# A change to a kernel

A Trainium2 kernel in raw Bass. Each change is traced through the code before it is run; then its result is given, and at the end why.

## The inputs

From the reference program:

~~~python
D_MODEL = 1024
BATCH = 1
SEQ = 256
DEPTH = 2
GRID_W = 64
CTX_LEN = 256
MIX_WIDTH = D_MODEL
A_WIDTH = MIX_WIDTH // 2
B_WIDTH = MIX_WIDTH - A_WIDTH
SHORT_CONV_W = 3
CONFORMER_CONV_W = 31
AB_IN = 3 * A_WIDTH + 2 * B_WIDTH
C_HEAD_DIM = 64
C_V_DIM = 2 * C_HEAD_DIM
C_HEADS = (MIX_WIDTH // 2) // C_V_DIM
C_QK = C_HEADS * 2 * C_HEAD_DIM
C_V = C_HEADS * C_V_DIM
HY_WIDTH = MIX_WIDTH - C_V
CD_IN = 2 * C_QK + C_V + 3 * HY_WIDTH
Q_BLOCK = 128
ROPE_THETA = 10000.0
HY_BANDS = 16
HY_EMB = 2 * HY_BANDS + 1
HY_ORDER = 64
HY_MIN_DECAY = math.log(1e-2) / 1.5
HY_MAX_DECAY = math.log(1e-2) / 0.3
N_EXPERTS = 16
EXPERT_FF = 1024
EC_CAPACITY = 2
NORM_EPS = 1e-6
SUBLN_EPS = 1e-5
NA_HEADS = 8
NA_HEAD_DIM = 64
NA_WIN_ROWS = 8
NA_WIN_COLS = 16
NA_QCOL_BLOCK = NA_WIN_COLS
NA_KCOL_BLOCK = 2 * NA_WIN_COLS
SW_HEADS = 8
SW_KV_HEADS = 2
SW_HEAD_DIM = 64
SW_WINDOW = 128
SW_BLOCK = 128
REL_BUCKETS = 32
REL_MAX_DIST = 128
D_FF = 2816
N_BRANCHES = 2
EPS = 1e-6
NEG = -1e30
def setup_inputs(seed=0):
    out = dict(first_inputs(seed))
    for name, value in second_inputs(seed + 1).items():
        if name != "x":
            out[name + "_2"] = value
    return out
def setup_inputs(seed=0):
    import zlib
    import numpy as np
    out = dict(_drawn_inputs(seed))
    spreads = {}
    factors = {'conv_b_bias': 7.278,
     'ln_b_g': 2.731,
     'ln_b_b': 8.0,
     'g_q': 4.969,
     'g_k': 5.701,
     'lam_q2': 8.0,
     'lam_k2': 6.277,
     'g_subln': 3.351,
     'hf_b1': 3.569,
     'hf_freq': 4.902,
     'hf_b2': 2.731,
     'mix_norm_2': 3.719,
     'b_gate_2': 8.0,
     'na_q_norm_2': 8.0,
     'na_k_norm_2': 8.0,
     'na_rpb_2': 4.141,
     'sw_q_norm_2': 8.0,
     'sw_k_norm_2': 8.0,
     'sw_sink_2': 8.0,
     't5_rel_table_2': 8.0}
    for name, (base, spread) in spreads.items():
        noise = np.random.default_rng([zlib.crc32(name.encode()), seed]).standard_normal(out[name].shape)
        drawn = base * np.exp(spread * noise) if base else spread * noise
        out[name] = jnp.asarray(drawn.astype(out[name].dtype))
    for name, factor in factors.items():
        out[name] = (out[name] * factor).astype(out[name].dtype)
    return out
~~~

## The kernel

This version passes the check below. Parts that the changes do not touch are left out, as marked.

~~~python
import math
import numpy as np
import concourse.bass as bass
from concourse import mybir
F32 = mybir.dt.float32
ACT = mybir.ActivationFunctionType
ALU = mybir.AluOpType
AX = mybir.AxisListType
P = 128
D = 1024
KB = D // P
T = 256
NS = 2
TT = T // P
AW = 512
JB = AW // P
HEADS = 4
NE, CAP = 16, 32
EG = 4
# ... lines 20 to 22 left out
GRID = 64
ROWS = T // GRID
NA_H, SW_H, DH = 8, 8, 64
# ... lines 26 to 29 left out
TWO_PI = 2.0 * math.pi
ROUND = 1.5 * 2.0 ** 23
SLOTS, SLOT = 14, 2048
# ... lines 33 to 35 left out
def columns(*names):
    at, out = 0, {}
    for name, n in names:
        out[name] = (at, n)
        at += n
# ... lines 41 to 54 stand in the diff
    return np.ascontiguousarray(v.reshape(-1, P).T)
def padded(v):
    out = np.zeros((P, v.shape[1]), np.float32)
    out[:v.shape[0]] = v
    return out
def twice(v):
    return np.concatenate([v, v]).reshape(P, 1)
def pack_vectors(a):
# ... lines 63 to 69 stand in the diff
    col["w_router"] = a["w_router"].reshape(2, KB, P, NE).transpose(2, 0, 1, 3).reshape(P, -1)
    return np.ascontiguousarray(np.concatenate([col[n] for n in VEC], axis=1))
def pack_layer_vectors(a):
    lots = []
    for l in range(LAYERS):
        col = {n: blocks(a[n + "_2"][l]) for n in ("ffn1_norm", "mix_norm", "ffn2_norm", "b_gate")}
        col |= {n: twice(a[n + "_2"][l]) for n in ("na_q_norm", "na_k_norm", "sw_q_norm", "sw_k_norm")}
        lots.append(np.concatenate([col[n] for n in LVEC], axis=1))
    return np.ascontiguousarray(np.concatenate(lots, axis=1))
def by_rows(m):
# ... lines 80 to 91 stand in the diff
    bands = np.linspace(1e-4, 15, 16, dtype=f32)
    ang = ((f32(TWO_PI / T) * t)[:, None] * bands[None]).astype(np.float64)
    z = np.concatenate([np.linspace(0.0, 1.0, T)[:, None], np.cos(ang), -np.sin(ang)], axis=1)
    dist = np.abs(t - T // 2) / (T // 2)
    rate = np.abs(np.linspace(math.log(1e-2) / 1.5, math.log(1e-2) / 0.3, AW))
    decay = np.exp(-dist[:, None].astype(np.float64) * rate[None])
# ... lines 98 to 115 stand in the diff
    na = np.where((k % GRID >= start) & (k % GRID < start + 16), 0.0, NEG)
    rel = np.arange(2 * T) - (T - 1)
# ... lines 118 to 129 left out
    def up(self, key=None, steps=1):
        self.n += steps * self.unit
        if key is not None:
            assert key not in self.table, key
            self.table[key] = self.n
        return self.sem, steps * self.unit
    def at(self, key):
        return self.sem, 1 if self.known is None else self.known[key]
    def now(self):
        return self.sem, self.n
# ... lines 140 to 142 left out
    def wait_ge(self, sem, value):
        if value > self.seen.get(sem.name, 0):
            self.seen[sem.name] = value
            self.eng.wait_ge(sem, value)
class Box:
    pass
def chunk_plan(a):
    plan = []
    def add(name, src):
        plan.append((name, src, src.shape[0] // P))
# ... lines 153 to 194 left out
    def ada_section(l, sec):
        for q in range(KB // 2):
            add(("ada_section", l, sec, q), a["w_ada"][l, 2 * P * q:2 * P * (q + 1), D * sec:D * sec + D])
# ... lines 198 to 204 stand in the diff
    experts(1)
    def ffn(l, n):
        gate, up, down = (a[f"ffn{n}_w_{x}_2"][l] for x in ("gate", "up", "down"))
# ... lines 208 to 224 left out
AB_STEPS = (("glu", 0), ("conv", 0), ("glu", 1), ("glu", 2), ("conv", 1), ("glu", 3), ("conv", 2), ("conv", 3))
# ... lines 226 to 234 left out
FIRST_BANK, TURN_BANK = 6, 7
# ... lines 236 to 238 left out
DOWN_PLACE = (2, 3, 0, 1, 2, 3, 0, 1, 0, 2, 3)
# ... lines 240 to 272 left out
        to = out[i:i + n].reshape(P, n, SLOT)
# ... lines 274 to 276 left out
def memory(nc):
    M = Box()
# ... lines 279 to 283 left out
        part = nc.alloc_sbuf_tensor_at(name, [P, n], F32, offset=at)[:, :]
# ... lines 285 to 289 left out
        at = top[0]
        top[0] = -(-(at + 4 * math.prod(shape)) // 32) * 32
        return put(name, at, *shape)
    class Carve:
        def __init__(self, at, end):
            self.at, self.end = at, end
        def __call__(self, name, *shape):
            at = -(-self.at // 8) * 8
            self.at = at + math.prod(shape)
            assert self.at <= self.end, (name, self.at, self.end)
            return put(name, arena + 4 * at, *shape)
    M.ring = [hold(f"ring{s}", 2 * SLOT) for s in range(SLOTS // 2)]
    M.H, M.U = hold("hidden", NS, KB, T), hold("normed", NS, KB, T)
    M.vec, M.kept = hold("vectors", NVEC), hold("kept", NKEPT)
    M.lvec = hold("layer_vectors", LAYERS, NLVEC)
    M.sinks = hold("sinks", LAYERS, SW_H)
    modulation = top[0]
    M.MOD = hold("modulation", 2, 6, KB, NS)
    M.FOLD = hold("folded_gains", 2, 2, KB, NS)
    M.small = hold("small", 256)
    M.cond = M.small.rearrange("p (k m) -> p k m", k=KB)
    M.eps = hold("epsilons", 2)
    arena = top[0]
    assert arena + 4 * ARENA <= nc.sbuf_usable_end
    M.banks = [nc.alloc_psum_tensor(f"bank{b}", [P, 512], F32) for b in range(8)]
# ... lines 315 to 321 stand in the diff
    c = Carve(0, end1)
    M.ada_row, M.ada_turned = c("ada_row", 512), c("ada_turned", 2, 32)
    after_ada = c.at
    ab.sq, ab.SG = c("ab_squares", 2, 512), c("ab_sigmoid", 512)
    low = c.at
    ab.rinv, ab.mean, ab.GI = c("ab_rinv", 512), c("ab_mean", 512), c("ab_gate_in", 512)
# ... lines 328 to 332 left out
    ab.z, ab.turns, ab.arg, ab.hid = c("hf_z", T), c("hf_turns", T), c("hf_arg", T), c("hf_hidden", T)
    ab.fw1, ab.fw2, ab.fw3 = c("hf_w1", 64), c("hf_w2", 64), c("hf_w3", AW)
    ab.sum = c("ab_ln_sum", 512)
    ab.first_sq = ab.Y.rearrange("p (s i) n -> p s i n", s=NS)
    ab.ones = ab.mean[:, 0:P]
    ab.decay = ab.Y[:, JB:JB + TT, :]
    M.moe = []
    for l in range(2):
        m = Box()
        S = NS - l
        m.streams = tuple(range(S))
# ... lines 344 to 346 left out
        m.root, m.rinv = c(f"moe{l}_root", 8), c(f"moe{l}_rinv", 8)
# ... lines 348 to 355 left out
        at = -(-third.at // 8) * 8
# ... lines 357 to 363 left out
        m.AF, m.POS, m.tmp = last(f"moe{l}_affinity", TT, S * NE), last(f"moe{l}_slot", TT, S * NE), last(f"moe{l}_tmp", TT * S, NE)
# ... lines 365 to 370 left out
    chunk = lambda name, at: put(name, arena + 4 * at, SLOT)
    n = end1 - 4 * SLOT - (2 * KB * NE + 2 * NE + 16)
    M.more_ring = {0: [[chunk("ring_filter_freq", end1 + TT * 2 * T), chunk("ring_pads", -(-low // 8) * 8)],
                       [chunk("ring_z", -(-low // 8) * 8 + SLOT), chunk("ring_filter", -(-high // 8) * 8)]],
                   1: [[put("ring_low", arena + 4 * n, 2 * SLOT)], [put("ring_high", arena + 4 * (n + 2 * SLOT), 2 * SLOT)],
                       [put("ring_far", arena + 4 * end1, 2 * SLOT)],
# ... lines 377 to 383 stand in the diff
    cd.PROD, cd.GO, cd.UT = c("cd_product", JB, T), c("cd_gate_out", JB, T), c("cd_product_t", TT, AW)
# ... lines 385 to 391 stand in the diff
            M.U[:, 1].rearrange("p k t -> p (k t)").rearrange("p (b n) -> p b n", b=4)]
    m = M.moe[1]
    M.squares = {"moe0": ab.sq, "moe1": m.SG.rearrange("p (n t) -> p n t", n=2), "cd": cd.sq}
    cd.last_sq = [M.moe[0].SG, cd.sq[:, 1], cd.sq[:, 0]]
    M.squares_sum = {"moe0": ab.SG, "moe1": m.HT.rearrange("p a b -> p (a b)")[:, 0:T], "cd": cd.rinv}
# ... lines 397 to 405 left out
    y.rinv = put("late_rinv", modulation, T)
# ... lines 407 to 415 left out
    heads = y.HID.rearrange("p n t -> p (n t)")
# ... lines 417 to 423 left out
    y.by_token = [spare[:, 1024 * i:1024 * i + 1024].rearrange("p (t f) -> p t f", t=TT) for i in range(2)]
# ... lines 425 to 430 left out
    y.g8, y.stats = [M.small[:, 2 * l:2 * l + 2] for l in range(LAYERS)], M.small[:, 16:16 + 16 * 8]
    y.rinv_t, y.rinv_8 = M.small[:, 144:144 + TT], M.small[:, 146:146 + TT]
    y.head_sums, y.head_roots = ([M.small[:, at + 16 * i:at + 16 * i + 16] for i in range(2)] for at in (160, 192))
# ... lines 434 to 441 left out
CD_FIRST = KB - 3
SHIFT_BANK = (3, 1)
SUM_BANK = (5, 2)
# ... lines 445 to 451 stand in the diff
        return M.vec[:, at:at + n]
    return vec
def kept_of(M, name):
    at, n = KEPT[name]
    return M.kept[:, at:at + n]
def layer_vec_of(M, l):
    def lvec(name, i=0):
        at = LVEC[name][0] + i
# ... lines 460 to 470 left out
def flat(x):
    return x.rearrange("p n t -> p (n t)")
# ... lines 473 to 475 left out
    S = Box()
    S.tensor = Signal(nc, "tensor_done", known)
    S.scalar = Signal(nc, "scalar_done", known)
    S.vector = Signal(nc, "vector_done", known)
    S.pool = Signal(nc, "pool_done", known)
    S.chunk = Signal(nc, "chunk_free", known)
    S.landed = [Signal(nc, f"landed{s}", known, 16) for s in range(SLOTS + 12)]
    S.into = {n: Signal(nc, f"in_{n}", known, 16) for n in
              ("vectors", "kept", "x", "ctx", "filter", "decay", "dft", "middle", "idft", "layers", "late", "sw_bias", "na_bias")}
    S.distance = Signal(nc, "out_distance", known, 16)
    S.sent = Signal(nc, "out_sent", known, 16)
# ... lines 487 to 489 left out
        self.plan, self.S = plan, S
# ... lines 491 to 495 left out
        at = lambda *name: self.index[name] // 2
        come = self.come = [at("expert", 0, 0, 0, 0) + 1, at("expert", 1, 0, 0, 0) + 3]
        go = [at("expert", 0, NE // 2, 0, 0), at("gate", 0, 1, 0)]
        waiting, self.place, self.before = list(range(own)), {}, {}
        last = {}
# ... lines 501 to 512 left out
        at = i % 2
# ... lines 514 to 517 left out
        before = self.before[i // 2]
# ... lines 519 to 522 left out
    def tile(self, name):
        i = self.index[name]
        return self.slots(i, 1)[0][0].rearrange("p (k n) -> p k n", k=self.plan[i][2])
    def arrival(self, i):
        return self.S.landed[2 * self.place[i // 2] + i % 2]
    def landed(self, name):
        i = self.first[self.index[name]]
        return self.arrival(i).at(i)
    def free(self, name, n=1):
        assert self.S.chunk.n + n == self.index[name] + 1, (name, self.S.chunk.n, self.index[name])
        return self.S.chunk.up(name, n)
# ... lines 534 to 536 left out
def sync_program(nc, a, out, M, S, ring):
# ... lines 538 to 549 left out
    for i, n in transfers(ring.plan):
# ... lines 551 to 557 left out
        for piece, (to, chunks) in enumerate(ring.slots(i, n)):
            last = piece == len(ring.slots(i, n)) - 1
# ... lines 560 to 563 left out
    for p in range(KB // 2):
# ... lines 565 to 567 left out
        nc.sync.dma_start(rows, M.late.h0[:, 4 * half:4 * half + 4, P * t:P * t + P]).then_inc(*S.sent.up("out" if p == KB // 2 - 1 else None))
# ... lines 569 to 571 left out
def tensor_program(nc, M, S, ring):
# ... lines 573 to 579 stand in the diff
    def turn(o, x):
        return nc.tensor.transpose(o, x, ident[0:x.shape[0], 0:x.shape[0]])
    def ada_columns(c):
# ... lines 583 to 586 left out
        for h in range(2):
            pe.wait_ge(*ring.landed(("ada_columns", h, c)))
# ... lines 589 to 601 left out
        tiles = [ring.tile(("ada", l, pair, h, q)) for h in range(2)]
# ... lines 603 to 626 left out
    def section_turn(sec):
        _, (b, at), row, _ = section_of(M, sec)
        pe.wait_ge(*A.at(("section_row", sec)))
        for c in range(2):
            ins = turn(bank[b][:, at + P * c:at + P * c + P], row[:, P * c:P * c + P])
        ins.then_inc(*done.up(("section_turn", sec)))
# ... lines 633 to 737 left out
        def product(b, tile, half, ks=range(KB)):
# ... lines 739 to 920 left out
        last = NE // EG - 1
# ... lines 922 to 979 left out
    def mixer_cd():
        cd = M.cd
# ... lines 982 to 986 left out
        square_sums_of(cd.last_sq[2], NS, 0, True).then_inc(*done.up(("cd", "sum")))
        section_part(4, 2)
# ... lines 989 to 1051 stand in the diff
            i = CONVS.index((c, n))
            tile = ring.tile(name)
            pe.wait_ge(*ring.landed(name))
            pe.wait_ge(*(V.at(("v", 0, i)) if i < 2 else A.at(("conv",) + CONVS[i - 2])))
            for half in range(2):
                for k in range(KB):
# ... lines 1058 to 1066 stand in the diff
            pe.wait_ge(*V.at(("probs", h, qt)))
# ... lines 1068 to 1079 stand in the diff
                ins = mm(bank[5][:, 0:T], cd.V[:, kb, P * h:P * h + P], cd.PT[:, kb, :], kb == 0, kb == 3)
            ins.then_inc(*done.up(("values", h)))
        def sub_sum(h):
            pe.wait_ge(*A.at(("sub_square", h)))
            mm(bank[5][:, T:2 * T], ones, cd.Y[:, h, :], True, True).then_inc(*done.up(("sub_sum", h)))
        def product_turned():
            pe.wait_ge(*V.at(("product", 1, 1)))
            pe.wait_ge(*A.at(("exp", HEADS - 1, 3)))
# ... lines 1088 to 1096 left out
        def back_in_time(blk):
            pe.wait_ge(*V.at("filtered"))
            pe.wait_ge(*I["idft"].at("all"))
            if blk in (0, 3):
                pe.wait_ge(*A.at(("conv",) + CONVS[4 if blk == 0 else 5]))
# ... lines 1102 to 1117 stand in the diff
        short_conv(0, 1)
# ... lines 1119 to 1163 left out
        def group(tag, c, squares, between=None, after_x=None, after_z=None, after_w=None):
# ... lines 1165 to 1241 left out
        def ffn(n, squares, between=None):
# ... lines 1243 to 1318 left out
        def heads_turned(r):
            def turn_heads(c):
                what = MIX_GROUPS[c][0]
                pe.wait_ge(*V.at(("head_normed", l, what, r)))
                if r:
                    pe.wait_ge(*A.at(("head", l, what, 0)))
                else:
                    pe.wait_ge(*A.at(("head", l, MIX_GROUPS[c - 1][0], 1) if c else ("mix", l, "root")))
                for j in range(2):
                    for t in range(TT):
                        f = T * r + P * j
                        ins = turn(bank[TURN_BANK][:, T * j + P * t:T * j + P * t + P], y.by_token[c % 2][:, t, f:f + P])
                ins.then_inc(*done.up(("head_turned", l, what, r)))
            return turn_heads
# ... lines 1333 to 1450 left out
def scalar_program(nc, a, M, S, ring):
    act = Engine(nc.scalar)
    done, V, TE, I = S.scalar, S.vector, S.tensor, S.into
    vec, bank = vec_of(M), M.banks
    H, U = M.H, M.U
    MAIN, SUB = M.eps[:, 0:1], M.eps[:, 1:2]
    def load(name, dst, src, key=None):
        nc.scalar.dma_start(dst, src).then_inc(*I[name].up(key))
# ... lines 1459 to 1466 stand in the diff
    def ada_row(l, pair):
        act.wait_ge(*S.chunk.at(("ada", l, pair, 1, KB // 2 - 1)))
        nc.scalar.copy(M.ada_row, bank[ADA_BANKS[l, pair][0]][:, :]).then_inc(*done.up(("ada_row", l, pair)))
    def ada_turned(l, pair):
        act.wait_ge(*TE.at(("ada_turn", l, pair)))
        if 3 * l + pair >= 2:
            act.wait_ge(*V.at(("ada",) + divmod(3 * l + pair - 2, 3)))
        nc.scalar.copy(turned_of(M, l, pair), bank[ADA_BANKS[l, pair][1]][:, :].rearrange("p (c j m) -> p c j m", c=4, j=4)[:, :, :, 0:NS]).then_inc(*done.up(("ada_turned", l, pair)))
    def section_row(sec):
        act.wait_ge(*S.chunk.at(("ada_section", 1, sec, KB // 2 - 1)))
        b, _, row, _ = section_of(M, sec)
        nc.scalar.copy(row, bank[b][:, 0:2 * P]).then_inc(*done.up(("section_row", sec)))
    def section_turned(sec):
        act.wait_ge(*TE.at(("section_turn", sec)))
        _, (b, at), _, turned = section_of(M, sec)
        nc.scalar.copy(turned.rearrange("p (c j s) -> p c j s", c=2, j=4),
                       bank[b][:, at:at + 2 * P].rearrange("p (c j m) -> p c j m", c=2, j=4)[:, :, :, 0:NS]).then_inc(*done.up(("section_turned", sec)))
# ... lines 1484 to 1492 left out
    def mixer_ab():
# ... lines 1494 to 1511 left out
        for c in range(KB // 2):
# ... lines 1513 to 1515 left out
            nc.scalar.copy(turned[:, c], bank[7][:, P * c:P * c + P].rearrange("p (j m) -> p j m", j=4)[:, :, 0:NS]).then_inc(*done.up(("ada_column_turned", c)))
            act.wait_ge(*V.at(("fold_columns", c)))
            for k in (2 * c, 2 * c + 1):
                act.wait_ge(*V.at(("ab", "scaled", k, 1)))
                nc.scalar.activation(U[:, 1, k, :], U[:, 1, k, :], ACT.Identity, bias=M.MOD[:, 0, 0, k, 1:2],
                                     scale=M.FOLD[:, 0, 0, k, 1:2]).then_inc(*done.up(("ab", "normed", k)))
        e = EARLY["decay"][0], EARLY["dft"][0]
        load("filter", ab.fw1[0:33, :], a["hf_w1"][0])
        load("filter", ab.fw2[0:64, :], a["hf_w2"][0])
        load("filter", ab.fw3[0:64, :], a["hf_w3"][0])
# ... lines 1526 to 1533 stand in the diff
        for n, (kind, j) in enumerate(AB_STEPS):
# ... lines 1535 to 1563 left out
        to = M.squares[tag][:, k % 2] if k else M.squares_sum[tag]
# ... lines 1565 to 1567 left out
        before = k - 3 if own else k - 2
# ... lines 1569 to 1643 left out
    def mixer_cd():
        cd = M.cd
# ... lines 1646 to 1648 left out
        act.wait_ge(*TE.at(("cd", "sum")))
# ... lines 1650 to 1677 stand in the diff
            i = CONVS.index((c, n))
            act.wait_ge(*S.chunk.at(("in_cd", conv_chunk(c, n))))
            act.wait_ge(*V.at(("conv",) + CONVS[i - 1] if i else "pad_zero"))
            nc.scalar.copy(cd.pad[:, :, 1:T + 1], bank[6 + i % 2][:, :].rearrange("p (c t) -> p c t", c=2)).then_inc(*done.up(("conv", c, n)))
        def scores(h):
            for b in range(4):
                act.wait_ge(*V.at(("score_max", h, b)))
                nc.scalar.activation(cd.E[h % 2][:, b, :], bank[b][:, :], ACT.Exp, bias=cd.stats[:, h % 2, b, 0:1],
                                     accum_out=cd.stats[:, h % 2, b, 1:2]).then_inc(*done.up(("exp", h, b)))
# ... lines 1687 to 1693 stand in the diff
            nc.scalar.activation(cd.Y[:, h, :], bank[5][:, 0:T], ACT.Square).then_inc(*done.up(("sub_square", h)))
# ... lines 1695 to 1697 left out
        def product_turned():
            for t in range(TT):
                act.wait_ge(*TE.at(("product_t", t)))
                nc.scalar.copy(cd.UT[:, t, :], bank[t][:, :]).then_inc(*done.up(("product_t", t)))
# ... lines 1702 to 1778 left out
        gain = {"qa": y.g8[l][:, 0:1], "ka": layer_vec_of(M, l)("na_k_norm"), "qs": y.g8[l][:, 1:2], "ks": layer_vec_of(M, l)("sw_k_norm")}
        def head_squares(sums, to, x, first):
            for h in range(x.shape[1] // DH):
                part = slice(DH * h, DH * h + DH)
                ins = nc.scalar.activation(to[:, part], x[:, part], ACT.Square, accum_out=sums[:, first + h:first + h + 1])
                ins.then_inc(*done.up())
# ... lines 1785 to 1896 left out
def vector_program(nc, M, S, ring):
    dve = Engine(nc.vector)
    done, A, TE, I = S.vector, S.scalar, S.tensor, S.into
    v = nc.vector
# ... lines 1901 to 1908 stand in the diff
        dve.wait_ge(*A.at(key))
        v.reciprocal(x, x).then_inc(*done.up(name))
        dve.wait_ge(*done.now())
    def ada(l, pair):
# ... lines 1913 to 1919 left out
    def section(sec):
# ... lines 1921 to 1923 left out
        to = M.MOD[:, 1, sec].rearrange("p (j c) s -> p j c s", c=2)
        v.tensor_tensor(to, turned, bias, ALU.add).then_inc(*done.up(("ada", 1, 2) if sec == 4 else ("ada_late",)))
# ... lines 1926 to 1933 left out
        x, turns, hi = ab.arg[0:64, :], ab.turns[0:64, :], 6.28125
# ... lines 1935 to 2088 left out
        rinv = m.rinv[:, 0:TT * S_]
# ... lines 2090 to 2095 left out
        by_token = m.tmp.rearrange("p (t s) e -> p t (s e)", t=TT)
# ... lines 2097 to 2108 left out
        src, dst, spare = bank[5][:, 0:T], m.W1, m.W0
# ... lines 2110 to 2207 left out
    def mixer_cd():
        cd = M.cd
        for n in (1, 2):
            dve.wait_ge(*A.at(("cd", "square", CD_FIRST + n)))
# ... lines 2212 to 2218 stand in the diff
        v.reciprocal(cd.tinv, cd.root).then_inc(*done.up())
        dve.wait_ge(*done.now())
        inverse = cd.tinv.rearrange("p (t s o) -> p s t o", s=NS, o=1).broadcast_to([P, NS, TT, P])
        ident = kept_of(M, "ident").rearrange("p (s t c) -> p s t c", s=1, t=1).broadcast_to([P, NS, TT, P])
        v.tensor_tensor(cd.diag.rearrange("p (s t) c -> p s t c", s=NS), ident, inverse, ALU.mult).then_inc(*done.up(("cd", "diagonal")))
        dve.wait_ge(*TE.at(("cd", "rinv")))
        scaled("cd", 1, 0, (0, 1), bank[5][:, :])
        dve.wait_ge(*TE.at("lambda_sums"))
        v.tensor_copy(cd.lam[:, 2:4], bank[7][:, 0:2]).then_inc(*done.up("lambda_copied"))
        section(4)
# ... lines 2229 to 2248 stand in the diff
            for half in range(2):
                blk = first // P + 2 * c + half
                o = cd.gated[:, T * half:T * half + T] if dst is None else dst[:, 2 * c + half, :]
                v.tensor_scalar(o, cd.pad[:, half, 0:T], vec("conv_d", blk), None, ALU.mult).then_inc(*done.up())
# ... lines 2253 to 2259 left out
                    v.tensor_tensor(cd.PROD[:, 2 * c + half, :], cd.PROD[:, 2 * c + half, :], o, ALU.mult).then_inc(*done.up(("product", c, half)))
# ... lines 2261 to 2295 left out
        def back_in_time(blk):
            y = cd.Y[:, HEADS + blk, :]
            dve.wait_ge(*TE.at(("hyena", blk)))
            v.scalar_tensor_tensor(out=y, in0=cd.PROD[:, blk, :], scalar=vec("hf_bias", blk), in1=bank[TIME_BANK[blk]][:, 0:T], op0=ALU.mult,
# ... lines 2300 to 2330 stand in the diff
        sub_norm(0)
        probs(2)
# ... lines 2333 to 2347 left out
    def gained(l, name, ks):
# ... lines 2349 to 2351 left out
        at = LVEC[name + "_norm"][0]
        gain = M.lvec[:, l, at + ks[0]:at + ks[-1] + 1].rearrange("p (k o) -> p k o", o=1).broadcast_to([P, len(ks), T])
        v.tensor_tensor(U[:, 0, ks[0]:ks[-1] + 1, :], M.late.h0[:, ks[0]:ks[-1] + 1, :], gain, ALU.mult).then_inc(*done.up((name, l, "gained", ks[-1])))
    def quarter_gained(l, name, half, t):
        at = LVEC[name + "_norm"][0] + 4 * half
        gain = M.lvec[:, l, at:at + 4].rearrange("p (k o) -> p k o", o=1).broadcast_to([P, 4, P])
        part = lambda x: x[:, 4 * half:4 * half + 4, P * t:P * t + P]
# ... lines 2359 to 2501 left out
            def add(to, x, what, key=None):
                w = product_of(what)
                dve.wait_ge(*done.now())
                v.tensor_tensor(to, x, w, ALU.add).then_inc(*done.up(key))
# ... lines 2506 to 2651 left out
def pool_program(nc, a, M, S, ring):
    pool = Engine(nc.gpsimd)
    done, V, A, TE, I = S.pool, S.vector, S.scalar, S.tensor, S.into
    y = M.late
    def squares_added(tag, n=KB - 1):
        to = M.squares_sum[tag]
# ... lines 2658 to 2665 left out
        gate, up, tw = ring.tile(names[0]), ring.tile(names[1]), y.TW[0]
# ... lines 2667 to 2692 left out
    for l in range(LAYERS):
# ... lines 2694 to 2698 left out
        for t in range(TT):
            for h in range(0, NA_H, 2):
                mask = y.NA_MASK[:, t, :].rearrange("p (o k) -> p o k", o=1).broadcast_to([P, 2, T])
                part = y.NA_BIAS[:, h:h + 2, t, :]
# ... lines 2703 to 2706 left out
    M, S = memory(nc), signals(nc, known)
    ring = Ring(plan, M, S)
# ... lines 2709 to 2716 left out
def lay_out(inputs):
    given = {n: np.asarray(v) for n, v in inputs.items()}
# ... lines 2719 to 2721 left out
    out["x_t"] = np.ascontiguousarray(by_rows(given["x"][0].T))
# ... lines 2723 to 2729 stand in the diff
    from concourse import bacc
# ... lines 2731 to 2742 left out
~~~

## The check

Each version is built for the chip and then run in the instruction-level simulator with its race detector on. The run must end, and the outputs must be finite and agree with the reference within bounds. A version can fail by a data race, a semaphore race, a deadlock, NaN or inf, wrong values, a read of memory that it has not written, or a refusal by the build. The simulator fills memory that was never written with NaN and refuses most reads of bytes that still belong to an earlier tile.

## Change 1, to the kernel above

~~~diff
--- before.py
+++ after.py
@@ -41,14 +41,16 @@
     return out, at
 VEC, NVEC = columns(("c", KB), ("c_ctx", KB), ("b_ada", 2 * 6 * KB), ("g_mix", 2 * KB), ("g_ffn", 2 * KB),
                     ("conv_a", TAPS_A * JB), ("conv_b", TAPS_B * JB), ("conv_b_bias", JB), ("ln_b_g", JB),
-                    ("ln_b_b", JB), ("g_q", 1), ("g_k", 1), ("lam_q1", 1), ("lam_q2", 1), ("lam_k1", 1),
+                    ("ln_b_b", JB), ("g_k", 1), ("lam_q1", 1), ("lam_q2", 1), ("lam_k1", 1),
                     ("lam_k2", 1), ("g_subln", 1), ("conv_d", 3 * 3 * JB), ("hf_bias", JB), ("hf_b1", 1),
                     ("hf_freq", 1), ("hf_b2", 1), ("w_router", 2 * KB * NE))
 LVEC, NLVEC = columns(("ffn1_norm", KB), ("mix_norm", KB), ("ffn2_norm", KB), ("b_gate", 2 * KB),
                       ("na_q_norm", 1), ("na_k_norm", 1), ("sw_q_norm", 1), ("sw_k_norm", 1))
-KEPT, NKEPT = columns(("ident", P), ("ones", P), ("halves", P), ("rope_swap", P), ("slot_no", CAP))
+KEPT, NKEPT = columns(("ident", P), ("ones", P), ("slot_no", CAP))
 EARLY, NEARLY = columns(("z", T), ("decay", TT * AW), ("dft", TT * 2 * T))
-MIDDLE, NMIDDLE = columns(("cos", T), ("sin", T), ("idft", 4 * T))
+MIDDLE, NMIDDLE = columns(("rope", 2 * TT * DH), ("gains", 4 * DH), ("idft", 4 * T))
+PAIRED = [32 * q + 16 * a + f for a in range(2) for q in range(2) for f in range(16)]
+PARTNER = PAIRED[32:] + PAIRED[:32]
 LATE, NLATE = columns(("na_mask", TT * T), ("bucket", 2 * T), ("table", SW_H))
 RELS = 33
 def blocks(v):
@@ -63,7 +65,7 @@
     col = {"c": blocks(a["c"]), "c_ctx": blocks(a["c_ctx"]), "b_ada": blocks(a["b_ada"]),
            "g_mix": blocks(a["g_mix"]), "g_ffn": blocks(a["g_ffn"]), "conv_a": blocks(a["conv_a"]),
            "conv_b": blocks(a["conv_b"]), "conv_b_bias": blocks(a["conv_b_bias"]), "ln_b_g": blocks(a["ln_b_g"]),
-           "ln_b_b": blocks(a["ln_b_b"]), "g_q": twice(a["g_q"][0]), "g_k": twice(a["g_k"][0]),
+           "ln_b_b": blocks(a["ln_b_b"]), "g_k": twice(a["g_k"][0][PAIRED]),
            "g_subln": blocks(a["g_subln"]), "conv_d": blocks(a["conv_d"]), "hf_bias": blocks(a["hf_bias"])}
     for n in ("lam_q1", "lam_q2", "lam_k1", "lam_k2", "hf_b1", "hf_freq", "hf_b2"):
         col[n] = padded(a[n][0].reshape(-1, 1))
@@ -80,12 +82,8 @@
     n = m.shape[0] // P
     return m.reshape(n, P, -1).transpose(1, 0, 2).reshape(P, -1)
 def kept_constants():
-    halves = np.kron(np.eye(2), np.ones((DH, DH)))
-    swap = np.zeros((P, P))
-    for f in range(P):
-        swap[f ^ 16, f] = 1.0
     slot_no = np.tile(np.arange(1, CAP + 1), (P, 1))
-    return np.concatenate([np.eye(P), np.ones((P, P)), halves, swap, slot_no], axis=1).astype(np.float32)
+    return np.concatenate([np.eye(P), np.ones((P, P)), slot_no], axis=1).astype(np.float32)
 def early_constants():
     f32 = np.float32
     t = np.arange(T, dtype=f32)
@@ -98,18 +96,19 @@
     ph = np.pi * np.outer(np.arange(T), np.arange(T) + 0.5) / T
     dft = np.concatenate([np.cos(ph), -np.sin(ph)], axis=1)
     return np.concatenate([padded(z.T), by_rows(decay), by_rows(dft)], axis=1).astype(f32)
-def middle_constants():
+def middle_constants(g_q, g_k):
     f32 = np.float32
     inv = (f32(10000.0) ** (-np.arange(16, dtype=f32) / f32(16))).astype(f32)
     tok = np.arange(T)
     row, col = (tok // GRID).astype(f32), (tok % GRID).astype(f32)
-    f = np.arange(P) % DH
-    ang = np.where((f < 32)[:, None], row[None], col[None]).astype(f32) * inv[f % 16][:, None]
+    f = np.array(PAIRED)
+    ang = np.where((f < 32)[None], row[:, None], col[:, None]).astype(f32) * inv[f % 16][None]
     ang = ang.astype(f32).astype(np.float64)
-    cos, sin = np.cos(ang), np.sin(ang) * np.where((f % 32 < 16), -1.0, 1.0)[:, None]
+    cos, sin = np.cos(ang), np.sin(ang) * np.where((f % 32 < 16), -1.0, 1.0)[None]
+    gains = np.tile(np.concatenate([g_q[PAIRED], g_q[PARTNER], g_k[PAIRED], g_k[PARTNER]]), (P, 1))
     ph = np.pi * np.outer(np.arange(T) + 0.5, np.arange(T) + T // 2) / T
     idft = np.concatenate([np.cos(ph), -np.sin(ph)], axis=0) / T
-    return np.concatenate([cos, sin, by_rows(idft)], axis=1).astype(f32)
+    return np.concatenate([by_rows(cos), by_rows(sin), gains, by_rows(idft)], axis=1).astype(f32)
 def late_constants(table):
     q, k = np.arange(T)[:, None], np.arange(T)[None]
     start = np.clip(q % GRID - 8, 0, GRID - 16)
@@ -198,7 +197,8 @@
     experts(0)
     ada_section(1, 4)
     for c0 in (512, 768, 0, 256, 1024, 1280, *(conv_chunk(*x) for x in CONVS)):
-        add(("in_cd", c0), a["w_in_cd"][0][:, c0:c0 + 256])
+        w = a["w_in_cd"][0][:, c0:c0 + 256]
+        add(("in_cd", c0), w.reshape(D, -1, DH)[:, :, PAIRED].reshape(D, -1) if c0 < 1024 else w)
     for c in range(KB // 2):
         add(("out_cd", c), a["w_out_cd"][0][:, 256 * c:256 * c + 256])
     ada_section(1, 5)
@@ -315,7 +315,7 @@
     end1 = ARENA - NMIDDLE - 2048 - TT * 2 * T
     far = Carve(end1, ARENA)
     M.dft, M.HF = far("dft", TT, 2 * T), far("filter_freq", 4, AW)
-    M.COS, M.SIN = far("cos", T), far("sin", T)
+    M.rope, M.gains = far("rope", 2, TT * DH), far("rope_gains", 4, DH)
     at = far.at
     M.idft, M.htok = far("idft", 4, T), Carve(at, ARENA)("hf_taps", TT, AW)
     ab = M.ab = Box()
@@ -377,7 +377,10 @@
                        [M.H[:, 1].rearrange("p k t -> p (k t)"), M.U[:, 1].rearrange("p k t -> p (k t)")]]}
     cd = M.cd = Box()
     c = Carve(0, end1)
-    cd.var_q, cd.var_k = c("cd_var_q", HEADS, T), c("cd_var_k", HEADS, NS * T)
+    cd.by_token, cd.rotated = c("cd_by_token", 4, 512), c("cd_rotated", 512)
+    cd.turns = {"q": c("cd_rotation_q", 2, TT * DH), "k": M.rope}
+    cd.head_sums, cd.head_roots = c("cd_head_sums", 6, 8), c("cd_head_roots", 6, 8)
+    c = Carve(KB * T + 2 * TT * TT * P, end1)
     again = Carve(0, c.at)
     cd.Y, cd.PT = again("cd_y", KB, T), again("cd_probs_t", 2 * TT, TT * P)
     cd.Q, cd.K, cd.V = c("cd_q", HEADS, T), c("cd_k", HEADS, NS * T), c("cd_v", NS * TT, HEADS * P)
@@ -385,7 +388,7 @@
     cd.sq, cd.rinv = c("cd_squares", 2, 512), c("cd_rinv", 512)
     cd.pad, cd.gated = c("cd_pad", 2, T + 2), cd.UT[:, 0, :]
     cd.t1, cd.t2 = cd.sq[:, 0, :], cd.sq[:, 1, :]
-    cd.stats, cd.lam, cd.gq8, cd.gsub = c("cd_stats", 2, 4, 4), c("cd_lam", 4), c("cd_gq", 1), c("cd_gsub", 1)
+    cd.stats, cd.lam, cd.gsub = c("cd_stats", 2, 4, 4), c("cd_lam", 4), c("cd_gsub", 1)
     cd.root, cd.tinv = c("cd_root", NS * TT), c("cd_token_rinv", NS * TT)
     cd.diag = cd.rinv.rearrange("p (c t) -> p c t", c=NS * TT)
     cd.E = [M.H[:, 1].rearrange("p k t -> p (k t)").rearrange("p (b n) -> p b n", b=4),
@@ -445,7 +448,8 @@
 ADA_BANKS = {(l, pair): (6, 7) for l, pair in ((0, 1), (0, 2), (1, 0))} | {(1, 1): (3, 4)}
 SPECTRUM_BANK = {0: 2, 2: 3, 1: 0, 3: 1}
 TIME_BANK = (6, 0, 1, 7)
-SWAP_BANK = {"k": (6, 7, 6, 7), "q": (6, 7, 4, 5)}
+HEAD_TILES = (("k", 0, 0), ("k", 0, 1), ("k", 1, 0), ("k", 1, 1), ("q", 0, 0), ("q", 0, 1))
+CD_VALUES_BANK = {(1, 0): 0, (1, 1): 1, (0, 0): 6, (0, 1): 7}
 def vec_of(M):
     def vec(name, i=0, n=1):
         at = VEC[name][0] + i
@@ -573,7 +577,7 @@
     pe = Engine(nc.tensor)
     done, V, A, I = S.tensor, S.vector, S.scalar, S.into
     vec, bank = vec_of(M), M.banks
-    ident, ones, halves, swap = (kept_of(M, n) for n in ("ident", "ones", "halves", "rope_swap"))
+    ident, ones = (kept_of(M, n) for n in ("ident", "ones"))
     U = M.U
     def mm(o, lhsT, rhs, start, stop):
         return nc.tensor.matmul(o, lhsT, rhs, start=start, stop=stop, skip_group_check=True)
@@ -989,63 +993,49 @@
         section_part(4, 3)
         pe.wait_ge(*V.at(("cd", "diagonal")))
         mm(bank[5][:, :], ones, flat(cd.diag), True, True).then_inc(*done.up(("cd", "rinv")))
-        def project_head(what, h, c0, x, n):
-            name = ("in_cd", c0 + 256 * (h // 2))
-            tile = ring.tile(name)
-            pe.wait_ge(*ring.landed(name))
-            for k in range(KB):
-                pe.wait_ge(*A.at(("cd", "normed", k, NS - 1)))
-                ins = mm(bank[h][:, 0:n], tile[:, k, P * (h % 2):P * (h % 2) + P], x(k), k == 0, k == KB - 1)
-            ins.then_inc(*(ring.free(name) if h % 2 else done.up((what, "product", h))))
-        def norm_head(what, h, n):
-            b = 4 + h % 2
-            if what == "q" or h >= 2:
-                pe.wait_ge(*A.at((what, "root", h - 2) if h >= 2 else ("k", "root", h + 2)))
-            pe.wait_ge(*A.at((what, "square", h)))
-            mm(bank[b][:, 0:n], halves, cd.sq[:, h % 2, 0:n], True, True).then_inc(*done.up((what, "sum", h)))
-        def rope_k(h):
-            pe.wait_ge(*V.at(("k", "normed", h)))
-            if h:
-                pe.wait_ge(*V.at("lambda_copied" if h == 1 else ("k", "sines", h - 2)))
-            mm(bank[SWAP_BANK["k"][h]][:, 0:T], swap, cd.K[:, h, 0:T], True, True).then_inc(*done.up(("k", "swapped", h)))
-        def rope_q(h):
-            pe.wait_ge(*V.at(("q", "normed", h)))
-            pe.wait_ge(*(A.at(("q", "root", h)) if h >= 2 else V.at(("k", "sines", h + 2))))
-            mm(bank[SWAP_BANK["q"][h]][:, 0:T], swap, cd.Q[:, h, :], True, True).then_inc(*done.up(("q", "swapped", h)))
-        for h in range(HEADS):
-            if h == 3:
-                pe.wait_ge(*A.at(("section_turned", 4)))
-            project_head("k", h, 512, lambda k: U[:, :, k, :], 512)
-            if h == 0:
-                section_turn(4)
-                pe.wait_ge(*V.at("lambda_products"))
-                mm(bank[7][:, 0:2], ones, cd.lam[:, 0:2], True, True).then_inc(*done.up("lambda_sums"))
-            if h >= 1:
-                norm_head("k", h - 1, 512)
-            if h >= 2:
-                rope_k(h - 2)
-        for h in range(HEADS):
-            pe.wait_ge(*A.at(("k", "square", h)))
-            project_head("q", h, 0, lambda k: U[:, 0, k, :], T)
-            if h == 0:
-                norm_head("k", 3, 512)
-            else:
-                norm_head("q", h - 1, T)
-                if h < 3:
-                    rope_k(h + 1)
-                else:
-                    rope_q(0)
-        def values_in(s, t, between=None):
-            b = 6 + t
-            pe.wait_ge(*V.at(("q", "sines", t) if s else ("v", 1, t)))
-            names = [("in_cd", 1024), ("in_cd", 1280)]
+        def by_token(b, names, s, t, between=None):
             for c, name in enumerate(names):
+                tile = ring.tile(name)
                 pe.wait_ge(*ring.landed(name))
                 for k in range(KB):
-                    ins = mm(bank[b][:, 256 * c:256 * c + 256], U[:, s, k, P * t:P * t + P], ring.tile(name)[:, k, :],
-                             k == 0, k == KB - 1)
+                    pe.wait_ge(*A.at(("cd", "normed", k, s)))
+                    ins = mm(bank[b][:, 256 * c:256 * c + 256], U[:, s, k, P * t:P * t + P], tile[:, k, :], k == 0, k == KB - 1)
                 if c == 0 and between:
                     between()
+            return ins
+        def heads(i):
+            what, s, t = HEAD_TILES[i]
+            names = [("in_cd", c0) for c0 in ((512, 768) if what == "k" else (0, 256))]
+            last = i in (3, 5)
+            by_token(i, names, s, t).then_inc(*(ring.free(names[1], 2) if last else done.up(("heads", i))))
+        def heads_turned(i):
+            pe.wait_ge(*V.at(("heads", i)))
+            if i >= 2:
+                pe.wait_ge(*A.at(("heads_turned", i - 2)))
+            elif i == 1:
+                pe.wait_ge(*V.at("lambda_copied"))
+            for h in range(HEADS):
+                ins = turn(bank[6 + i % 2][:, P * h:P * h + P], cd.by_token[:, i % 4, P * h:P * h + P])
+            ins.then_inc(*done.up(("heads_turned", i)))
+        heads(0)
+        section_turn(4)
+        pe.wait_ge(*V.at("lambda_products"))
+        mm(bank[7][:, 0:2], ones, cd.lam[:, 0:2], True, True).then_inc(*done.up("lambda_sums"))
+        heads(1)
+        pe.wait_ge(*A.at(("section_row", 4)))
+        heads(2)
+        pe.wait_ge(*A.at(("section_turned", 4)))
+        heads(3)
+        heads(4)
+        heads_turned(0)
+        heads_turned(1)
+        heads(5)
+        heads_turned(2)
+        heads_turned(3)
+        def values_in(s, t, between=None):
+            pe.wait_ge(*(V.at(("heads", t)) if s else A.at(("heads_turned", 4 + t))))
+            names = [("in_cd", 1024), ("in_cd", 1280)]
+            ins = by_token(CD_VALUES_BANK[s, t], names, s, t, between)
             ins.then_inc(*(ring.free(names[1], 2) if (s, t) == (0, TT - 1) else done.up(("v", s, t))))
         def short_conv(c, n):
             name = ("in_cd", conv_chunk(c, n))
@@ -1058,9 +1048,9 @@
                     ins = mm(bank[6 + i % 2][:, T * half:T * half + T], tile[:, k, P * half:P * half + P], U[:, 0, k, :], k == 0, k == KB - 1)
             ins.then_inc(*ring.free(name))
         def scores(h):
-            pe.wait_ge(*V.at(("q", "roped", h)))
+            pe.wait_ge(*A.at(("heads_turned", 5)))
             for b in range(4):
-                pe.wait_ge(*(A.at(("exp", h - 1, b)) if h else A.at(("q", "square", b))))
+                pe.wait_ge(*(A.at(("exp", h - 1, b)) if h else V.at(("v", 1, b) if b < 2 else ("heads", b))))
                 p0 = 64 * (b % 2)
                 mm(bank[b][:, :], cd.Q[p0:p0 + 64, h, P * (b // 2):P * (b // 2) + P], cd.K[p0:p0 + 64, h, :], True, True).then_inc(*done.up(("scores", h, b)))
         def turned(h, qt):
@@ -1068,12 +1058,12 @@
             if qt or h:
                 pe.wait_ge(*A.at(("turned", h, 0) if qt else ("turned", h - 1, 1)))
             else:
-                pe.wait_ge(*V.at(("q", "sines", 2)))
+                pe.wait_ge(*V.at(("heads", 4)))
             for kb in range(4):
                 ins = turn(bank[4][:, P * kb:P * kb + P], cd.E[h % 2][:, 2 * qt, P * kb:P * kb + P])
             ins.then_inc(*done.up(("turned", h, qt)))
         def values(h):
-            pe.wait_ge(*V.at(("attended", h - 1) if h else ("q", "sines", 3)))
+            pe.wait_ge(*V.at(("attended", h - 1) if h else ("heads", 5)))
             pe.wait_ge(*V.at(("v", 0, TT - 1)))
             pe.wait_ge(*A.at(("turned", h, 1)))
             for kb in range(4):
@@ -1102,16 +1092,15 @@
             for f in range(4):
                 ins = mm(bank[TIME_BANK[blk]][:, 0:T], M.HF[:, f, P * blk:P * blk + P], M.idft[:, f, :], f == 0, f == 3)
             ins.then_inc(*done.up(("hyena", blk)))
-        values_in(1, 0, lambda: norm_head("q", 3, T))
-        rope_q(1)
+        values_in(1, 0)
+        heads_turned(4)
+        values_in(1, 1, lambda: heads_turned(5))
         scores(0)
-        rope_q(2)
-        values_in(1, 1, lambda: rope_q(3))
+        values_in(0, 0)
         turned(0, 0)
-        values_in(0, 0)
+        values_in(0, 1)
         scores(1)
         turned(0, 1)
-        values_in(0, 1)
         short_conv(0, 0)
         values(0)
         turned(1, 0)
@@ -1459,8 +1448,8 @@
     def root(key, o, total, scale, eps):
         nc.scalar.activation(o, total, ACT.Sqrt, bias=eps, scale=scale).then_inc(*done.up(key))
     def shifted(tag, l, n, streams):
-        for k in range(KB):
-            for s in streams:
+        for s in streams:
+            for k in range(KB):
                 act.wait_ge(*V.at((tag, "scaled", k, s)))
                 nc.scalar.activation(U[:, s, k, :], U[:, s, k, :], ACT.Identity,
                                      bias=M.MOD[:, l, 3 * n, k, s:s + 1]).then_inc(*done.up((tag, "normed", k, s)))
@@ -1526,8 +1515,8 @@
         load("filter", ab.z, a["early"][:, 0:e[0]], "all")
         load("decay", flat(ab.decay), a["early"][:, e[0]:e[1]], "all")
         load("dft", flat(M.dft), a["early"][:, e[1]:], "all")
-        load("middle", M.COS, a["middle"][:, 0:T])
-        load("middle", M.SIN, a["middle"][:, T:2 * T], "all")
+        load("middle", flat(M.rope), a["middle"][:, 0:T])
+        load("middle", flat(M.gains), a["middle"][:, T:2 * T], "all")
         load("layers", M.lvec.rearrange("p l n -> p (l n)"), a["layer_vectors"])
         load("layers", M.sinks.rearrange("p l n -> p (l n)"),
              bass.AP(tensor=a["sw_sink_2"].tensor, offset=0, ap=[[0, P], [1, LAYERS * SW_H]]), "all")
@@ -1650,28 +1639,37 @@
         root(("cd", "root"), cd.root, bank[0][:, 0:NS * TT], 1.0 / D, MAIN)
         shifted("cd", 1, 0, (0, 1))
         section_row(4)
-        def copy_head(what, h, dst, n):
-            act.wait_ge(*(S.chunk.at(("in_cd", (512 if what == "k" else 0) + 256 * (h // 2))) if h % 2 else TE.at((what, "product", h))))
-            nc.scalar.copy(dst[:, h, :], bank[h][:, 0:n]).then_inc(*done.up((what, "copied", h)))
-        def norm_head(what, h, n, var):
-            if h >= 2 or what == "q":
-                act.wait_ge(*TE.at((what, "sum", h - 2) if h >= 2 else ("k", "sum", 2 + h)))
-            nc.scalar.activation(cd.sq[:, h % 2, 0:n], bank[h][:, 0:n], ACT.Square).then_inc(*done.up((what, "square", h)))
-            act.wait_ge(*TE.at((what, "sum", h)))
-            root((what, "root", h), var[:, h, :], bank[4 + h % 2][:, 0:n], 1.0 / DH, MAIN)
-        for h in range(HEADS):
-            if h:
-                norm_head("k", h - 1, 512, cd.var_k)
-            copy_head("k", h, cd.K, 512)
-            if h == 0:
-                section_turned(4)
-        norm_head("k", 3, 512, cd.var_k)
-        act.wait_ge(*V.at(("ada", 1, 2)))
-        for h in range(HEADS):
-            if h:
-                norm_head("q", h - 1, T, cd.var_q)
-            copy_head("q", h, cd.Q, T)
-        norm_head("q", 3, T, cd.var_q)
+        section_turned(4)
+        def head_squares(i):
+            act.wait_ge(*(S.chunk.at(("in_cd", 768 if i == 3 else 256)) if i in (3, 5) else TE.at(("heads", i))))
+            if i == 1:
+                act.wait_ge(*V.at(("ada", 1, 2)))
+            if i >= 4:
+                act.wait_ge(*TE.at(("heads_turned", i - 4)))
+            for h in range(2 * HEADS):
+                part = slice(DH * h, DH * h + DH)
+                nc.scalar.activation(cd.by_token[:, i % 4, part], bank[i][:, part], ACT.Square,
+                                     accum_out=cd.head_sums[:, i, h:h + 1]).then_inc(*done.up())
+            act.wait_ge(*done.now())
+            root(("head_root", i), cd.head_roots[:, i, :], cd.head_sums[:, i, :], 1.0 / DH, MAIN)
+        def heads_out(i):
+            what, s, t = HEAD_TILES[i]
+            act.wait_ge(*TE.at(("heads_turned", i)))
+            to = cd.Q[:, :, P * t:P * t + P] if what == "q" else cd.K[:, :, T * s + P * t:T * s + P * t + P]
+            got = bank[6 + i % 2][:, :].rearrange("p (h t) -> p h t", h=HEADS)
+            key = done.up(("heads_turned", i))
+            if s:
+                nc.scalar.activation(to, got, ACT.Identity, scale=vec("g_k")).then_inc(*key)
+            else:
+                nc.scalar.copy(to, got).then_inc(*key)
+        for i in range(4):
+            head_squares(i)
+        heads_out(0)
+        head_squares(4)
+        heads_out(1)
+        head_squares(5)
+        for i in range(2, 6):
+            heads_out(i)
         act.wait_ge(*V.at("lambda_copied"))
         nc.scalar.activation(cd.lam[:, 2:4], cd.lam[:, 2:4], ACT.Exp).then_inc(*done.up("lambda"))
         def short_conv(c, n):
@@ -1687,7 +1685,7 @@
         def turned(h, qt):
             act.wait_ge(*TE.at(("turned", h, qt)))
             if h == 0:
-                act.wait_ge(*V.at(("q", "roped", HEADS - 1)))
+                act.wait_ge(*V.at(("heads", 5)))
             nc.scalar.copy(cd.PT[:, :, P * qt:P * qt + P], bank[4][:, :].rearrange("p (k q) -> p k q", k=4)).then_inc(*done.up(("turned", h, qt)))
         def values(h):
             act.wait_ge(*TE.at(("values", h)))
@@ -1901,8 +1899,8 @@
     vec, bank = vec_of(M), M.banks
     H, U = M.H, M.U
     def scaled(tag, l, n, streams, rinv):
-        for k in range(KB):
-            for i, s in enumerate(streams):
+        for i, s in enumerate(streams):
+            for k in range(KB):
                 v.scalar_tensor_tensor(out=U[:, s, k, :], in0=H[:, s, k, :], scalar=M.FOLD[:, l, n, k, s:s + 1],
                                        in1=rinv[:, i * T:i * T + T], op0=ALU.mult, op1=ALU.mult).then_inc(*done.up((tag, "scaled", k, s)))
     def invert(key, x, name=None):
@@ -2212,7 +2210,13 @@
             dve.wait_ge(*done.now())
             v.tensor_tensor(cd.last_sq[n], cd.last_sq[n - 1], cd.last_sq[n], ALU.add).then_inc(*done.up(("cd", "squares") if n == 2 else None))
         v.tensor_tensor(cd.lam[:, 0:2], vec("lam_q1", 0, 2), vec("lam_k1", 0, 2), ALU.mult).then_inc(*done.up("lambda_products"))
-        v.tensor_scalar(cd.gq8, vec("g_q"), DH ** -0.5, None, ALU.mult).then_inc(*done.up())
+        dve.wait_ge(*I["middle"].at("all"))
+        for what, at, scale in (("q", 0, DH ** -0.5), ("k", 2, 1.0)):
+            for n in range(2):
+                gain = M.gains[:, at + n, :].rearrange("p (o f) -> p o f", o=1).broadcast_to([P, TT, DH])
+                to, x = (z[:, n, :].rearrange("p (t f) -> p t f", t=TT) for z in (cd.turns[what], M.rope))
+                v.scalar_tensor_tensor(out=to, in0=x, scalar=scale, in1=gain, op0=ALU.mult, op1=ALU.mult).then_inc(*done.up())
+            dve.wait_ge(*done.now())
         v.tensor_scalar(cd.gsub, vec("g_subln"), 1.0 - LAM_INIT, None, ALU.mult).then_inc(*done.up("gains"))
         v.memset(cd.pad, 0.0).then_inc(*done.up("pad_zero"))
         dve.wait_ge(*A.at(("cd", "root")))
@@ -2229,20 +2233,29 @@
         fold(1, 1)
         dve.wait_ge(*done.now())
         router_weights(1)
-        dve.wait_ge(*I["middle"].at("all"))
-        def norm_head(what, x, h, n, var, gain):
-            invert((what, "root", h), var[:, h, :])
-            v.scalar_tensor_tensor(out=x[:, h, :], in0=x[:, h, :], scalar=gain, in1=var[:, h, :], op0=ALU.mult, op1=ALU.mult).then_inc(*done.up((what, "normed", h)))
-        def rope_head(what, x, h):
-            tmp = cd.rinv[:, T * (h % 2):T * (h % 2) + T]
-            dve.wait_ge(*TE.at((what, "swapped", h)))
-            v.tensor_tensor(tmp, bank[SWAP_BANK[what][h]][:, 0:T], M.SIN, ALU.mult).then_inc(*done.up((what, "sines", h)))
-            v.tensor_tensor(x[:, h, 0:T], x[:, h, 0:T], M.COS, ALU.mult).then_inc(*done.up())
+        def heads(i):
+            what, s, t = HEAD_TILES[i]
+            x, rotated = cd.by_token[:, i % 4, :], (cd.rotated, cd.rinv)[i % 2]
+            invert(("head_root", i), cd.head_roots[:, i, :])
+            by_head = lambda z: z.rearrange("p (h f) -> p h f", f=DH)
+            inv = cd.head_roots[:, i, :].rearrange("p (h o) -> p h o", o=1).broadcast_to([P, 2 * HEADS, DH])
+            ins = v.tensor_tensor(by_head(x), by_head(bank[i][:, :]), inv, ALU.mult)
+            if s:
+                ins.then_inc(*done.up(("heads", i)))
+                return
+            ins.then_inc(*done.up())
+            halves = lambda z: z.rearrange("p (h a f) -> p h a f", a=2, f=DH // 2)
+            cos, sin = (cd.turns[what][:, n, DH * t:DH * t + DH].rearrange("p (o a f) -> p o a f", o=1, a=2).broadcast_to(
+                [P, 2 * HEADS, 2, DH // 2]) for n in range(2))
             dve.wait_ge(*done.now())
-            v.tensor_tensor(x[:, h, 0:T], x[:, h, 0:T], tmp, ALU.add).then_inc(*done.up((what, "roped", h)))
+            v.tensor_tensor(halves(rotated), halves(x)[:, :, ::-1, :], sin, ALU.mult).then_inc(*done.up())
+            dve.wait_ge(*done.now())
+            v.tensor_tensor(halves(x), halves(x), cos, ALU.mult).then_inc(*done.up())
+            dve.wait_ge(*done.now())
+            v.tensor_tensor(x, x, rotated, ALU.add).then_inc(*done.up(("heads", i)))
         def values_in(s, t):
             dve.wait_ge(*(S.chunk.at(("in_cd", 1280)) if (s, t) == (0, TT - 1) else TE.at(("v", s, t))))
-            v.tensor_copy(cd.V[:, 2 * s + t, :], bank[6 + t][:, :]).then_inc(*done.up(("v", s, t)))
+            v.tensor_copy(cd.V[:, 2 * s + t, :], bank[CD_VALUES_BANK[s, t]][:, :]).then_inc(*done.up(("v", s, t)))
         def short_conv(c, n):
             first, dst = ((512, cd.PROD), (1024, None), (0, cd.GO))[n]
             dve.wait_ge(*A.at(("conv", c, n)))
@@ -2300,31 +2313,19 @@
                                    op1=ALU.add).then_inc(*done.up(("hyena", blk)))
             dve.wait_ge(*done.now())
             v.tensor_tensor(y, y, cd.GO[:, blk, :], ALU.mult).then_inc(*done.up(("hyena_gated", blk)))
-        gk = vec("g_k")
-        norm_head("k", cd.K, 0, 512, cd.var_k, gk)
-        for h in range(1, HEADS):
-            norm_head("k", cd.K, h, 512, cd.var_k, gk)
-            rope_head("k", cd.K, h - 1)
-        norm_head("q", cd.Q, 0, T, cd.var_q, cd.gq8)
-        rope_head("k", cd.K, 3)
-        norm_head("q", cd.Q, 1, T, cd.var_q, cd.gq8)
-        rope_head("q", cd.Q, 0)
-        norm_head("q", cd.Q, 2, T, cd.var_q, cd.gq8)
-        norm_head("q", cd.Q, 3, T, cd.var_q, cd.gq8)
-        rope_head("q", cd.Q, 1)
+        for i in range(len(HEAD_TILES)):
+            heads(i)
         values_in(1, 0)
+        values_in(1, 1)
         scores(0)
-        rope_head("q", cd.Q, 2)
-        rope_head("q", cd.Q, 3)
         dve.wait_ge(*A.at("lambda"))
         v.scalar_tensor_tensor(out=cd.lam[:, 0:1], in0=cd.lam[:, 2:3], scalar=LAM_INIT, in1=cd.lam[:, 3:4], op0=ALU.add,
                                op1=ALU.subtract).then_inc(*done.up("lambda"))
         probs(0)
-        values_in(1, 1)
         values_in(0, 0)
+        values_in(0, 1)
         scores(1)
         probs(1)
-        values_in(0, 1)
         short_conv(0, 0)
         short_conv(0, 1)
         scores(2)
@@ -2723,7 +2724,7 @@
     out["ctx_t"] = np.ascontiguousarray(by_rows(given["ctx"][0].T))
     out["vectors"] = pack_vectors(given)
     out["layer_vectors"] = pack_layer_vectors(given)
-    out["kept"], out["early"], out["middle"], out["late"] = (kept_constants(), early_constants(), middle_constants(),
+    out["kept"], out["early"], out["middle"], out["late"] = (kept_constants(), early_constants(), middle_constants(given["g_q"][0], given["g_k"][0]),
                                                             late_constants(given["t5_rel_table_2"]))
     return out, plan
 def kernel(**inputs):
~~~

### Trace

**Step 1. Hunks in order.**
- VEC drops `g_q`. KEPT drops `halves` and `rope_swap`. MIDDLE becomes rope 256, gains 256, idft 1024. PAIRED and PARTNER are new.
- `g_k` is packed in PAIRED order, and `kept_constants` and `middle_constants` follow.
- The query and key weight chunks are permuted within each head.
- `M.rope` and `M.gains` replace `M.COS` and `M.SIN`. `cd.by_token`, `rotated`, `turns`, `head_sums` and `head_roots` replace the variances. `cd.gq8` goes.
- HEAD_TILES and CD_VALUES_BANK are new.
- PE projects by token into banks 0..5 and transposes into banks 6/7. Values use banks 0, 1, 6, 7, and the waits of scores, turned and values change.
- ACT: `shifted` runs stream by stream, the loads are renamed, and `head_squares` and `heads_out` are new.
- DVE: `scaled` runs stream by stream, the rotation tables are folded with gains, `heads(i)` is new, and values are reordered.
- `lay_out` passes the gains.

**Step 2. Constants and loads.** MIDDLE was 256+256+1024 and is now 2·2·64+4·64+1024, again 1536, so `end1` and the idft columns stay. `by_rows(cos)` of a [256,64] array gives [128,128]. Cos and sin fill columns 0:256, matching `flat(M.rope)`, and the gains fill 256:512. `M.rope` and `M.gains` occupy the 512 words COS and SIN held, so `far.at` is unchanged.

**Step 3. Is the mathematics the same?** PAIRED is 0..15, 32..47, 16..31, 48..63. Position j and position j±32 hold features f and f^16, which is the old swap. The result is x[f]g[f]cos + x[f^16]g[f^16]sin. `turns[0]` is cos·g[PAIRED] and `turns[1]` is sin·g[PARTNER], so the partner gain is right. The sign still goes by f%32 of the original feature. Queries carry `DH ** -0.5` in both tables. Context keys (s=1) skip rotation and take `scale=vec("g_k")`, packed in PAIRED order twice over 128 partitions. Both sides of the dot product share the permutation.

**Step 4. Memory at the arena start.** by_token is 0..2047, rotated 2048..2559, turns q 2560..2815, sums 2816..2863 and roots 2864..2911. The next carve starts at 2048+1024=3072, where the old one ended. Y takes 0..2047 and PT 2048..3071. ACT's first PT write waits `V.at(("heads", 5))`, which comes no earlier than the last use of rotated, turns or roots. Y head writes follow `values(0)`, issued on PE after every `heads_turned`. These close.

**Step 5. The ADA buffers.** `M.ada_row` is 0..511 and `ada_turned` starts at 512. `section_of` is left out. If section 4 uses them, `head_squares(0)` writes slot 0 only after ACT's `section_turned(4)`, which waits on PE's section turn. `head_squares(1)` waits `("ada", 1, 2)`, raised by DVE after it reads turned. Both overlays are guarded.

**Step 6. Early DVE write of the tables.** Turns q lies where first-MoE data may lie. DVE writes it after the "cd" square waits and both `last_sq` additions. The n=1 read of moe0 SG is finished before n=2 through `done.now()`. The moe0 layout is partly left out, but final hidden blocks feed those squares. `M.rope` is read for q, a wait on `done.now()` stands, then it is rewritten in place for k. The middle load is awaited first.

**Step 7. Projection and banks.** `heads(0)` waits only for stream 0 normed. It writes bank 0, whose old reader, the ACT root, precedes `shifted` on that FIFO. Bank 5 is written by `heads(5)`, after `heads(2)` waited for stream 1, so DVE has left bank 5. Bank 2 waits section_row and bank 3 waits section_turned. Within a bank the second group's start clears bits, not the first group's finished data, as the Trainium skill's PSUM page states.

**Step 8. Ring.** The plan order is 512, 768, 0, 256, 1024, 1280. `heads(3)` frees 768 with n=2 and `heads(5)` frees 256 with n=2. The counter assertion holds, and ACT waits on exactly 768 and 256.

**Step 9. Slots by hand.**
- i=0: ACT writes squares into slot 0 and awaits its sums. DVE waits head_root 0, inverts, waits, and overwrites slot 0. PE transposes after V heads 0.
- i=3: DVE returns after the normalising product, with key ("heads",3).
- i=4: ACT waits TE heads_turned 0 before rewriting slot 0.
- i=5: it waits heads_turned 1 before slot 1.

`rotated` alternates with `cd.rinv`. `cd.diag` aliases rinv, but PE's read ended before `("cd", "rinv")`, which DVE awaited. Each dependent DVE operation has its own `done.now()` wait.

**Step 10. Can the engines lock?** PE issues heads 0..4, turns 0 and 1, heads 5, turns 2 and 3, values(1,0), turn 4, values(1,1) with turn 5 inside, then scores(0). ACT issues squares 0..3, out 0, squares 4, out 1, squares 5, outs 2..5. Turn 2 needs out 0, which needs squares 3, released by heads 3. Squares 5 needs heads 5, issued before turn 2. Turn 5 needs out 3 and V heads 5, both reachable. Turn 1 waits lambda_copied, and DVE reaches that after lambda_sums. No cycle appears.

**Step 11. Later banks.** values(1,0) enters bank 0 after V heads 0, and (1,1) enters bank 1 after V heads 1. (0,0) enters bank 6 after A heads_turned 4, and (0,1) enters bank 7 after 5. scores(0) waits V ("v",1,0) and ("v",1,1) for banks 0 and 1, and V heads 2 and 3 for banks 2 and 3. Bank 4 waits V heads 4, bank 5 V heads 5. DVE copies both stream-1 values before its scores(0). It copies (0,0) and (0,1) before scores(1), matching PE. The first two convolutions wait on ("v",0,i).

**Step 12. U as E[1].** Exp of head 1 overwrites `M.U[:, 1]`. scores(1) follows both stream-1 values on PE, and PE completes in order.

**Step 13. Operands.** `halves(x)[:, :, ::-1, :]` has three free dimensions with a step of -32. The diagonal product already uses three free dimensions, and the Trainium skill's SBUF page records backward-step VectorE reads. Whether the builder's slice takes `::-1` is not printed. `by_head(bank[i])` is the single PSUM input. All starts are partition 0, so the quadrant hazard is absent.

**Step 14. Stream-outer order elsewhere.** moe0 may also use these helpers, and its consumers are mostly left out. A wait on (k,1) still covers (k,0). Only a wait on (7,0) meant to cover stream 1 would break, and no such wait is printed. Keys resolve through `known`.

**Step 15. Weighing.** No printed line yields a fault. The riskiest new access is the rewrite of by_token slots 0 and 1, closed by `act.wait_ge(*TE.at(("heads_turned", i - 4)))`. Residual risk lies in the reversed slice and in unseen consumers of the new order. The forecast is a pass.

Verdict before the run: it passes the check (chance of passing: 80 in 100).

### Result

The version passed the check. It also gave the right result on a Trainium2 chip.

## Why change 1 passed

A near version read memory that it had not written, or went out of bounds:

~~~text
RuntimeError: Attempt to read data for sbuf tensor cd_head_sums_161 (id: 118) accessed memory that's potentially conflicting with
  - moe1_router_113 (line 284, 
~~~

From that version to this one:

~~~diff
--- before.py
+++ after.py
@@ -378,5 +378,8 @@
     cd = M.cd = Box()
     c = Carve(0, end1)
-    cd.by_token, cd.tmp = c("cd_by_token", 4, 512), c("cd_rotated", 2, 512)
+    cd.by_token, cd.rotated = c("cd_by_token", 4, 512), c("cd_rotated", 512)
+    cd.turns = {"q": c("cd_rotation_q", 2, TT * DH), "k": M.rope}
+    cd.head_sums, cd.head_roots = c("cd_head_sums", 6, 8), c("cd_head_roots", 6, 8)
+    c = Carve(KB * T + 2 * TT * TT * P, end1)
     again = Carve(0, c.at)
     cd.Y, cd.PT = again("cd_y", KB, T), again("cd_probs_t", 2 * TT, TT * P)
@@ -387,6 +390,4 @@
     cd.t1, cd.t2 = cd.sq[:, 0, :], cd.sq[:, 1, :]
     cd.stats, cd.lam, cd.gsub = c("cd_stats", 2, 4, 4), c("cd_lam", 4), c("cd_gsub", 1)
-    cd.turns = {"q": c("cd_rotation_q", 2, TT * DH), "k": M.rope}
-    cd.head_sums, cd.head_roots = c("cd_head_sums", 6, 8), c("cd_head_roots", 6, 8)
     cd.root, cd.tinv = c("cd_root", NS * TT), c("cd_token_rinv", NS * TT)
     cd.diag = cd.rinv.rearrange("p (c t) -> p c t", c=NS * TT)
@@ -1642,4 +1643,6 @@
         def head_squares(i):
             act.wait_ge(*(S.chunk.at(("in_cd", 768 if i == 3 else 256)) if i in (3, 5) else TE.at(("heads", i))))
+            if i == 1:
+                act.wait_ge(*V.at(("ada", 1, 2)))
             if i >= 4:
                 act.wait_ge(*TE.at(("heads_turned", i - 4)))
@@ -2233,5 +2236,5 @@
         def heads(i):
             what, s, t = HEAD_TILES[i]
-            x, rotated = cd.by_token[:, i % 4, :], cd.tmp[:, i % 2, :]
+            x, rotated = cd.by_token[:, i % 4, :], (cd.rotated, cd.rinv)[i % 2]
             invert(("head_root", i), cd.head_roots[:, i, :])
             by_head = lambda z: z.rearrange("p (h f) -> p h f", f=DH)
~~~

The easiest place to break was the placement of the new small buffers. The arena is carved by hand, and data of the second MoE already sits beyond the mixer's buffers: `router_weights(1)` is issued before DVE's first `heads(i)`.

In this version every new `cd` buffer fits in the old 3072-word prefix: `by_token` 2048, `rotated` 512, the query table 256, sums 48 and roots 48, 2912 words in all. The line `c = Carve(KB * T + 2 * TT * TT * P, end1)` then restarts at 2048 + 1024 = 3072, where the old variances (1024 + 2048) ended. Q, K, V and the buffers up to `cd.lam` keep their places. With `cd.gq8` gone, `cd.gsub`, `cd.root` and `cd.tinv` move 8 words lower, so the tail does not grow.

The near version filled the prefix with `by_token` and a two-row `cd.tmp` (2048 + 1024). It carved the query table, sums and roots after `cd.gsub`, 352 words more in the tail. Its message names that collision: `cd_head_sums` against `moe1_router`. The router's own carve is left out, so its exact offset is not shown. Using `cd.rinv` as the second rotation scratch frees the 512 words that let the prefix hold all of it. The repair also adds the wait on `("ada", 1, 2)` in `head_squares(1)`, which step 5 relies on. The message does not concern that wait.

The rule on bytes of another tile comes from the stated check and the message.

The trace in hindsight. The forecast was right. Step 4 decided it: its ranges up to 2911 and the restart at 3072 recount correctly, and they keep the sums out of the tail. It did not ask what lies at the tail, never named `moe1_router`, and step 15 ranked another access as the riskiest.
Step 7 is false in "waits only for stream 0 normed": `by_token` also waits `ring.landed(name)`.
Step 14 is too narrow in "Only a wait on (7,0)": in the old order a wait on (k,0) for any k above 0 also covered stream 1 of the earlier blocks, and in the new order it does not.
Steps 5, 6 and 14 leaned on left-out lines: `section_of`, the moe0 layout and the moe0 consumers.
The pass settles that the reversed slice builds and gives right values, on the chip too, and that the stream-outer order broke no consumer in the run made.

To carry over. When a change adds buffers to a hand-carved arena, add up each carve in words and check that the buffers after it stay put, because another phase's live data may lie just past the old end.
